# A change to a kernel

A Trainium2 kernel in raw Bass. Each change is traced through the code before it is run; then its result is given, and at the end why.

## The inputs

From the reference program:

~~~python
D_MODEL = 1024
BATCH = 1
SEQ = 512
DEPTH = 1
HEAD_DIM = 64
NSA_HEADS = 8
NSA_KV_GROUPS = 2
SWA_HEADS = 8
SWA_KV_GROUPS = 2
FOX_HEADS = 8
MIX_WIDTH = 8 * HEAD_DIM
N_BRANCH = 3
Q_BLOCK = 128
CMP_LEN = 32
CMP_STRIDE = 16
CMP_HIDDEN = 256
SLC_LEN = 64
SLC_TOPK = 8
NSA_WINDOW = 256
SWA_WINDOW = 128
N_BUCKETS = 32
MAX_DISTANCE = 128
D_FF = 256 * ((8 * D_MODEL // 3 + 255) // 256)
CONV_WIDTH = 3
RMS_EPS = 1e-6
NEG_INF = -1e30
FORCE_SCORE = 1e9
N_QK_GAINS = 6
KV_A = NSA_KV_GROUPS * HEAD_DIM
KV_B = SWA_KV_GROUPS * HEAD_DIM
IN_SPLITS = (
    ('a_q', NSA_HEADS * HEAD_DIM), ('a_kc', KV_A), ('a_vc', KV_A), ('a_ks', KV_A), ('a_vs', KV_A),
    ('a_kw', KV_A), ('a_vw', KV_A), ('a_gate', NSA_HEADS * 3),
    ('b_q', SWA_HEADS * HEAD_DIM), ('b_k', KV_B), ('b_v', KV_B),
    ('c_q', FOX_HEADS * HEAD_DIM), ('c_k', FOX_HEADS * HEAD_DIM), ('c_v', FOX_HEADS * HEAD_DIM),
    ('c_f', FOX_HEADS),
    ('merge', N_BRANCH * D_MODEL),
)
DEPTH_2 = 2
def setup_inputs(seed=0):
    out = dict(first_inputs(seed))
    for name, value in second_inputs(seed + 1).items():
        if name != "x":
            out[name + "_2"] = value
    return out
def setup_inputs(seed=0):
    import zlib
    import numpy as np
    out = dict(_drawn_inputs(seed))
    spreads = {}
    factors = {'qk_gain': 2.922,
     'sinks': 7.727,
     'conv_b': 3.78,
     'b_ada_2': 2.752,
     'q_scale_2': 8.0,
     'k_scale_2': 8.0,
     'sgu_ln_g_2': 25.069,
     'sgu_ln_b_2': 25.059,
     'b_spatial_2': 25.528,
     'w_branch_a_2': 3.224}
    for name, (base, spread) in spreads.items():
        noise = np.random.default_rng([zlib.crc32(name.encode()), seed]).standard_normal(out[name].shape)
        drawn = base * np.exp(spread * noise) if base else spread * noise
        out[name] = jnp.asarray(drawn.astype(out[name].dtype))
    for name, factor in factors.items():
        out[name] = (out[name] * factor).astype(out[name].dtype)
    return out
~~~

## The kernel

This version passes the check below. Parts that the changes do not touch are left out, as marked.

~~~python
from contextlib import ExitStack
import numpy as np
import concourse.bass as bass
from concourse import mybir
F32 = mybir.dt.float32
R32 = mybir.dt.float32r
ACT = mybir.ActivationFunctionType
ALU = mybir.AluOpType
AX = mybir.AxisListType
P = 128
T = 512
TT = T // P
D = 1024
DK = D // P
HD = 64
# ... lines 16 to 24 left out
LAYERS = 2
# ... lines 26 to 30 left out
SMALL = 4 * DK + 2
# ... lines 32 to 41 left out
    ident = np.eye(P, dtype=np.float32)
    block = ((p // HD) == (c // HD)).astype(np.float32)
# ... lines 44 to 75 left out
    before = (np.arange(P)[:, None] < np.arange(P)[None, :]).astype(np.float32)
    count = np.broadcast_to(np.arange((T // P + 1) * P, dtype=np.float32), (P, (T // P + 1) * P))
# ... lines 78 to 83 left out
    side = np.arange(P) // HD
    n_rows = 2 * MAX_NORMED
    norm = np.zeros((P, NORM_W), np.float32)
# ... lines 87 to 94 left out
        self.sem, self.n, self.eng = sem, 0, eng
# ... lines 96 to 99 left out
class Program:
    def __init__(self, nc, dram):
        self.nc, self.dram, self.previous, self.stages = nc, dram, None, 0
    def sb(self, ctx, name, shape, dtype=F32):
        return ctx.enter_context(self.nc.sbuf_tensor(f"{name}_{self.stages}", shape, dtype))
    def ps(self, ctx, name, shape):
        return ctx.enter_context(self.nc.psum_tensor(f"{name}_{self.stages}", shape, F32))
    def stage(self, *names, pool_dma=()):
        return Stage(self, names, pool_dma)
# ... lines 109 to 114 left out
        self.prog, self.names, self.pool_dma = prog, names + pool_dma, pool_dma
# ... lines 116 to 120 left out
        self.block = nc.Block()
        block = self.block.__enter__()
        before = self.prog.previous
        if before is not None and before.sems:
            @block.sync
            def _(sp):
                for name, sem in zip(before.names, before.sems):
                    if name not in before.pool_dma:
                        sp.sem_clear(sem)
        if before is not None and before.pool_dma:
            @block.gpsimd
            def _(pool):
                for name, sem in zip(before.names, before.sems):
                    if name in before.pool_dma:
                        pool.dma_reset(range(sem.num, sem.num + 1))
                        pool.sem_clear(sem)
# ... lines 137 to 147 left out
        self.loaded = [ctx.enter_context(prog.nc.semaphore(f"weights_loaded_{i}")) for i in range(slots)]
# ... lines 149 to 158 left out
    def slot(self, c, k, n, at=0):
        return self.mem[:, c % self.slots, at:at + k * n].rearrange("p (k n) -> p k n", k=k)
    def run_ahead(self, sp, end):
        for c in range(self.issued, min(end + self.slots, len(self.chunks))):
            if c >= self.slots:
                sp.wait_ge(self.used, c - self.slots + 1)
            for at, k, n, part, src in self.chunks[c]:
                sp.dma_start(self.slot(c, k, n, at)[part], src).then_inc(self.loaded[c % self.slots], 16)
        self.issued = max(self.issued, min(end + self.slots, len(self.chunks)))
# ... lines 168 to 172 left out
class Split:
    SEMS = ("hi_ready", "lo_ready", "piece_used")
    BUFFERS = 3
    def __init__(self, prog, ctx, ring, pieces):
        self.ring, self.pieces = ring, pieces
        self.hi = prog.sb(ctx, "pieces_hi", [P, self.BUFFERS, 4, P], R32)
        self.lo = prog.sb(ctx, "pieces_lo", [P, self.BUFFERS, 4, P], R32)
# ... lines 180 to 183 left out
        chunk, view, leaves = self.pieces[i]
# ... lines 185 to 189 left out
        chunk, view, leaves = self.pieces[i]
        dve.wait_ge(s["hi_ready"], i + 1)
        hi, lo = [self.like(view, x[:, i % self.BUFFERS, :, :]) for x in (self.hi, self.lo)]
# ... lines 193 to 204 left out
class Modulation:
    def __init__(self, prog, ctx, cond, first, end, buffers):
        self.buffers = buffers
        self.prog, self.cond, self.first, self.end = prog, cond, first, end
# ... lines 209 to 211 left out
        self.bank = prog.ps(ctx, "ada_sums", [P, 4 * (end - first)])
        self.loaded = [ctx.enter_context(prog.nc.semaphore(f"ada_loaded_{first}_{i}")) for i in range(self.buffers)]
        self.row = ctx.enter_context(prog.nc.semaphore(f"ada_row_{first}"))
        self.summed = ctx.enter_context(prog.nc.semaphore(f"ada_summed_{first}"))
# ... lines 216 to 251 left out
        cols = slice(4 * self.first, 4 * self.end)
        with prog.stage("biased") as (block, s):
            @block.tensor
            def _(pe):
                self.sum_columns(pe, self.all_rows)
            @block.vector
            def _(dve):
                dve.wait_ge(self.summed, self.end - self.first)
                dve.tensor_tensor(mod[:, cols], self.bank[:, :], small[:, cols], ALU.add).then_inc(s["biased"], 1)
                if self.end == ADA * LAYERS:
                    dve.wait_ge(s["biased"], 1)
                    for l in range(LAYERS):
                        for scale in (SCALE1, SCALE2):
                            part = mod[:, 6 * DK * l + scale:6 * DK * l + scale + DK]
                            dve.tensor_scalar(part, part, 1.0, None, ALU.add)
        with prog.stage("none") as (block, s):
            @block.sync
            def _(sp):
                for sem in self.loaded + [self.row, self.summed]:
                    sp.sem_clear(sem)
def split_pair(prog, ctx):
    return [prog.sb(ctx, name, [P, DK, T], R32) for name in ("h_hi", "h_lo")]
def split_tiles(prog, src, hi, lo):
    with prog.stage("hi_ready") as (block, s):
        @block.scalar
        def _(act):
            for k in range(src.shape[1]):
                act.copy(hi[:, k, :], src[:, k, :]).then_inc(s["hi_ready"], 1)
        @block.vector
        def _(dve):
            for k in range(src.shape[1]):
                dve.wait_ge(s["hi_ready"], k + 1)
                dve.tensor_tensor(lo[:, k, :], src[:, k, :], hi[:, k, :].bitcast(F32), ALU.subtract)
def rows(w, k=DK):
    return w.rearrange("(k p) n -> p k n", p=P)
def vectors(prog, ring, groups, also=()):
    nc = prog.nc
    with ExitStack() as ctx:
        lines = prog.sb(ctx, "lines", [P, len(groups), P])
        bank = prog.ps(ctx, "lines_turned", [P, len(groups), P])
        with prog.stage("loaded", "also_loaded", "turned") as (block, s):
            @block.sync
            def _(sp):
                for i, (dst, views) in enumerate(groups):
                    for at, count, cols, view in views:
                        sp.dma_start(lines[at:at + count, i, cols], view).then_inc(s["loaded"], 16)
                for dst, src in also:
                    sp.dma_start(dst, src).then_inc(s["also_loaded"], 16)
                if ring:
                    ring.run_ahead(sp, 0)
                if also:
                    sp.wait_ge(s["also_loaded"], 16 * len(also))
            @block.tensor
            def _(pe):
                pe.wait_ge(s["loaded"], 16 * sum(len(views) for dst, views in groups))
                for i, (dst, views) in enumerate(groups):
                    n = dst.shape[-1]
                    last = pe.transpose(bank[:, i, 0:n], lines[0:n, i, :], prog.ident[0:n, 0:n])
                last.then_inc(s["turned"], 1)
            @block.vector
            def _(dve):
                dve.wait_ge(s["turned"], 1)
                for i, (dst, views) in enumerate(groups):
                    dve.tensor_copy(dst, bank[:, i, 0:dst.shape[-1]])
def as_rows(view):
    return view.rearrange("(k p) -> k p", p=P)
ALL, LEFT, RIGHT = slice(0, P), slice(0, HD), slice(HD, P)
# ... lines 319 to 322 left out
        root = prog.sb(ctx, "root", [P, T])
        rstd = prog.sb(ctx, "rstd", [P, T])
# ... lines 325 to 327 left out
            def _(act):
                for k in range(DK):
                    if k >= 2:
                        act.wait_ge(s["summed"], k - 1)
                    act.activation(sq[:, k % 2, :], src[:, k, :], ACT.Square).then_inc(s["squared"], 1)
                act.wait_ge(s["summed"], DK)
                act.activation(root[:, :], total[:, :], ACT.Sqrt, bias=prog.eps[:, 0:1],
                               scale=1.0 / D).then_inc(s["root_ready"], 1)
            @block.tensor
            def _(pe):
                for k in range(DK):
                    pe.wait_ge(s["squared"], k + 1)
                    pe.matmul(total[:, :], prog.ones[:, :], sq[:, k % 2, :], start=(k == 0),
                              stop=(k == DK - 1)).then_inc(s["summed"], 1)
            @block.vector
            def _(dve):
                dve.wait_ge(s["root_ready"], 1)
                dve.reciprocal(rstd[:, :], root[:, :]).then_inc(s["rstd_ready"], 1)
                dve.wait_ge(s["rstd_ready"], 1)
                for k in range(DK):
                    dve.scalar_tensor_tensor(out=dst[:, k, :], in0=src[:, k, :], scalar=gain[:, k:k + 1],
                                             in1=rstd[:, :], op0=ALU.mult, op1=ALU.mult)
def transpose_tiles(prog, jobs, pieces=1):
# ... lines 351 to 358 left out
            def _(pe):
                for j, (sources, dst) in enumerate(jobs):
                    if j >= 4:
                        pe.wait_ge(s["emptied_dve"] if j % 2 == 0 else s["emptied_act"], (j - 4) // 2 + 1)
                    for i, src in enumerate(sources):
                        last = pe.transpose(banks[:, j % 4, i * P:(i + 1) * P], src, prog.ident[:, :])
                    last.then_inc(s["turned"], 1)
            @block.vector
            def _(dve):
                for j in range(0, len(jobs), 2):
                    dve.wait_ge(s["turned"], j + 1)
                    dve.tensor_copy(jobs[j][1], bank(j)).then_inc(s["emptied_dve"], 1)
            @block.scalar
            def _(act):
                for j in range(1, len(jobs), 2):
                    act.wait_ge(s["turned"], j + 1)
                    act.copy(jobs[j][1], bank(j)).then_inc(s["emptied_act"], 1)
# ... lines 376 to 380 left out
        last = 0
# ... lines 382 to 391 left out
def project_heads(prog, ring, tiles, h, end, normed, turned, tables=(), forget=None, sinks=None):
# ... lines 393 to 397 left out
        root = prog.sb(ctx, "root", [n_rows, T])
        rstd = prog.sb(ctx, "rstd", [n_rows, T])
        gather = prog.gather
# ... lines 401 to 411 left out
        made = [BiasTables(prog, ctx, line, dst, group, reach, i) for i, (dst, group, reach) in enumerate(tables)]
        side = prog.stage(*Split.SEMS, "emptied_dve", "emptied_act", "squared", "summed", "root_ready", "rstd_ready",
                          "spread_ready", "normed", "turned", "kept", *BiasTables.names(len(made)), *Forget.SEMS,
                          "sinks_loaded")
# ... lines 416 to 431 left out
                def _(pool):
                    forget.clear_rows(pool, s)
# ... lines 434 to 547 left out
        self.prog, self.tables, self.group, self.order = prog, tables, group, order
        self.width = tables.shape[2]
        self.first = 1 + (H + 2) * order
# ... lines 551 to 568 left out
        view = scratch[:, P - 1:P - 1 + P * (L_TAB - 1)].rearrange("h (p c) -> p h c", c=L_TAB - 1)
# ... lines 570 to 593 left out
class Forget:
    SEMS = ("bias_loaded", "logs_ready", "rows_clear", "rows_step")
    def __init__(self, prog, ctx, f, left, right):
        self.prog, self.f, self.left, self.right = prog, f, left, right
# ... lines 598 to 605 left out
    def logs(self, act, s, step):
# ... lines 607 to 617 left out
        elif step == 3:
            act.wait_ge(s["logs_ready"], 3)
            act.activation(work[:, 1, :], work[:, 1, :], ACT.Ln, bias=1.0).then_inc(s["logs_ready"], 1)
    def rows(self, dve, s, step):
        work, left, right, minus, prog = self.work, self.left, self.right, self.minus, self.prog
        if step == 0:
            dve.wait_ge(s["logs_ready"], 4)
            dve.wait_ge(s["rows_clear"], 2)
            dve.scalar_tensor_tensor(out=work[:, 2, :], in0=work[:, 0, :], scalar=0.0, in1=work[:, 1, :], op0=ALU.min,
                                     op1=ALU.subtract).then_inc(s["rows_step"], 1)
# ... lines 628 to 631 left out
        elif step == 2:
            dve.wait_ge(s["rows_step"], 2)
            dve.tensor_copy(left[HD:HD + H, :], left[0:H, :]).then_inc(s["rows_step"], 1)
        elif step in (3, 4):
# ... lines 636 to 638 left out
            dve.tensor_scalar(minus[hi, :], left[lo, :], -1.0, None, ALU.mult).then_inc(s["rows_step"], 1)
# ... lines 640 to 649 left out
def attention(prog, units, oT):
    nc = prog.nc
    with ExitStack() as ctx:
# ... lines 653 to 661 left out
        with prog.stage("scores_ready", "logits_ready", "probs_ready", "scaled", "turned_ready", "probsT_ready",
# ... lines 663 to 666 left out
            def _(pe):
# ... lines 668 to 686 left out
                def weigh(p):
                    x = units[2 * p]
                    m, cols = x["tile"]
# ... lines 690 to 710 left out
            def _(act):
                def exponentials(u):
# ... lines 713 to 718 left out
                    act.activation(prob[:, u % 6, 0:x["n"]], prob[:, u % 6, 0:x["n"]], ACT.Exp,
                                   bias=low[:, u % 8:u % 8 + 1], scale=-1.0,
# ... lines 721 to 735 left out
            def _(dve):
                link = Chain(s["dve_step"], dve)
                def logits(u):
# ... lines 739 to 743 left out
                    bias = prog.zeros[:, 0:x["n"]] if x["bias"] is None else x["bias"]
# ... lines 745 to 747 left out
                def scale(u):
# ... lines 749 to 774 left out
def unit(q, k, n, v, tile, opens, closes, bias=None, extra=None, sink=None, minus_sink=None, factor=None, first=True,
         last=True):
# ... lines 777 to 780 left out
def first_chunks(d):
# ... lines 782 to 787 left out
    def add(name, *parts):
        out.setdefault(name, len(chunks))
        at, listed = 0, []
        for view in parts:
            k, n = view.shape[1], view.shape[2]
            listed.append((at, k, n, ALL, view))
# ... lines 794 to 809 left out
                rows(wb[b], 4)[:, :, m * P:(m + 1) * P])
    for m in range(2):
        add("w_out", wo[:, :, m * 512:(m + 1) * 512])
    for part in range(2):
        for m in range(part * FH, (part + 1) * FH, 2):
            cols = slice(m * P, min(m + 2, (part + 1) * FH) * P)
            add(f"ffn_{part}", wg[:, :, cols], wu[:, :, cols])
# ... lines 817 to 822 stand in the diff
    with ExitStack() as ctx:
        ada_small = prog.sb(ctx, "ada_small", [P, 6 * DK * LAYERS + DK])
        pos = late[:, 0:32].rearrange("p (w l) -> p w l", w=2)
        cond = ada_small[:, 6 * DK * LAYERS:6 * DK * LAYERS + DK]
        ring = Ring(prog, ctx, chunks, 3, 32 * P)
        small = prog.sb(ctx, "small", [P, 6 + 2 * DK + 4 * FT])
        at_norm, at_taps = 6, 6 + 2 * DK
        gains = small[:, 0:6]
        norm_mix, norm_ffn = small[:, at_norm:at_norm + DK], small[:, at_norm + DK:at_taps]
        conv_w = small[:, at_taps:at_taps + 3 * FT].rearrange("p (i f) -> p i f", i=3)
        conv_b = small[:, at_taps + 3 * FT:at_taps + 4 * FT]
        with ExitStack() as mixers:
            oT = prog.sb(mixers, "oT", [P, 3, 4, T])
            h = split_pair(prog, mixers)
            heads = mixers.enter_context(ExitStack())
# ... lines 838 to 853 stand in the diff
                     (at_taps + 3 * FT, FT, ALL, as_rows(d["conv_b"][0]))]
                    + [(at_taps + i * FT, FT, ALL, as_rows(d["conv_w"][0, i])) for i in range(3)])
            second = (ada_small[:, :], [(6 * DK * l, 6 * DK, ALL, as_rows(d["b_ada_2"][l])) for l in range(LAYERS)]
                      + [(6 * DK * LAYERS, DK, ALL, as_rows(d["c_2"][0]))])
            third = (late[:, :],
                     [(16 * which, 16, ALL, d["cmp_pos"][0, which].rearrange("(l two) d -> l (two d)", two=2))
                      for which in range(2)]
                     + [(32 + l * SMALL + i * DK, DK, ALL, as_rows(d[name][l])) for l in range(LAYERS) for i, name in
# ... lines 862 to 885 stand in the diff
                mixer_b(prog, ring, at, h, oT, gains, tables_b)
            mixer_c(prog, ring, at, h, oT, gains)
            heads.close()
            with ExitStack() as merged:
                ada = Modulation(prog, merged, cond, 0, ADA_MERGE, 2)
                y = [prog.sb(merged, name, [P, DK, T], R32) for name in ("y_hi", "y_lo")]
                merge_branches(prog, ring, at["merge"], h, oT, y, 3, ada)
                residual_product(prog, ring, at["w_out"], y, xT, ada=ada)
                ada.finish(prog, mod, ada_small)
        with ExitStack() as ffn:
            h = split_pair(prog, ffn)
            with ExitStack() as whole:
                hT = prog.sb(whole, "hT_ffn", [P, DK, T])
                norm_model(prog, xT, norm_ffn, hT)
                split_tiles(prog, hT, *h)
            ada = Modulation(prog, ffn, cond, ADA_MERGE, ADA * LAYERS, 3)
            for part in range(2):
                conv_ffn(prog, ring, at, part, h, xT, conv_w, conv_b, ada)
            ada.finish(prog, mod, ada_small)
        with prog.stage("none") as (block, s):
            @block.sync
            def _(sp):
                ring.clear(sp)
WHOLE = slice(0, T)
def feature_tiles(ring, chunk, stride, start, dst):
    w = ring.slot(chunk, DK, stride)
    return [(chunk, w[:, :, start + i * P:start + (i + 1) * P], [(ALL, WHOLE, dst[:, i, :])])
            for i in range(dst.shape[1])]
def twin_tiles(ring, chunk, stride, start, dst, shifted=False):
# ... lines 915 to 923 left out
def mixer_a(prog, ring, at, h, oT, gains, pos, tables_b):
    nc, d = prog.nc, prog.dram
    with ExitStack() as ctx:
# ... lines 927 to 953 left out
        for m in range(H // 2):
            for t in range(TT):
                tile = (m, slice(t * P, (t + 1) * P))
                for branch in range(3):
                    for h in (2 * m, 2 * m + 1):
                        g, side = h // 4, half(h)
# ... lines 960 to 963 left out
                        if branch == 0:
                            n = (t + 1) * P
                            units.append(unit(query, kT[side, 0, g, 0:n], n,
                                              [(P, v_tok[:, j, g * HD:(g + 1) * HD]) for j in range(t + 1)], tile,
                                              bias=tables[:, h, T - n:T], factor=gate, **ends))
                        elif branch == 1:
                            j0 = max(0, t - 2)
                            n = (t + 1 - j0) * P
                            units.append(unit(query, kT[side, 1, g, j0 * P:j0 * P + n], n,
                                              [(P, w_tok[:, j, g * HD:(g + 1) * HD]) for j in range(j0, t + 1)], tile,
                                              bias=near[:, h, :] if t >= 2 else tables[:, h, T - n:T], factor=gate,
                                              **ends))
                        else:
                            n = 7 + 8 * t
                            first = 415 - P * t
                            units.append(unit(query, kcT[side, g, 0:n], n, [(n, vc[0:n, g, :])], tile,
                                              bias=tables[:, h, first:first + 16 * (n - 1) + 1:16],
                                              factor=factors[:, h:h + 1] if t == 0 else gate, **ends))
        attention(prog, units, oT[:, 0, :, :])
def compress(prog, ring, at, cT, kcT, vc, pos, gain, tables, near, w_tok, factors):
    nc, d = prog.nc, prog.dram
    with ExitStack() as ctx:
# ... lines 986 to 993 left out
        root = prog.sb(ctx, "root", [n_rows, 2 * N_CMP])
        rstd = prog.sb(ctx, "rstd", [n_rows, 2 * N_CMP])
        total = prog.ps(ctx, "total", [P, T])
        with prog.stage("loaded", "window_ready", "hidden_ready", "gelu_ready", "keys_made", "out_ready", "keys_ready",
                        "squared", "summed", "root_ready", "rstd_ready", "spread_ready") as (block, s):
            @block.sync
            def _(sp):
                for which in range(2):
                    sp.dma_start(w2[:, which, :, :], rows(d["cmp_w2"][0, which], 2)).then_inc(s["loaded"], 16)
                ring.run_ahead(sp, at["cmp_w1"] + 2)
            @block.tensor
            def _(pe):
                pe.wait_ge(s["loaded"], 32)
# ... lines 1007 to 1027 left out
                first = n_rows - 2
# ... lines 1029 to 1041 left out
            def _(dve):
# ... lines 1043 to 1059 left out
                dve.reciprocal(rstd[:, :], root[:, :]).then_inc(s["rstd_ready"], 1)
# ... lines 1061 to 1066 left out
            def _(act):
# ... lines 1068 to 1076 left out
                act.activation(root[:, :], total[0:n_rows, 0:2 * N_CMP], ACT.Sqrt, bias=prog.eps[0:n_rows, 0:1],
                               scale=1.0 / HD).then_inc(s["root_ready"], 1)
# ... lines 1079 to 1138 left out
def merge_branches(prog, ring, c0, h, oT, y, n_branch, ada=None):
# ... lines 1140 to 1147 left out
        whole = [oT[:, m // 4, m % 4, :] for m in range(DK)]
# ... lines 1149 to 1161 left out
            def _(sp):
                ring.run_ahead(sp, c0 + n)
# ... lines 1164 to 1254 left out
def residual_product(prog, ring, c0, y, xT, factor=None, ada=None):
# ... lines 1256 to 1265 left out
            def _(sp):
                ring.run_ahead(sp, c0 + 2)
            @block.tensor
            def _(pe):
                for m in range(DK):
                    if m >= 4:
                        pe.wait_ge(s["added"], m - 3)
                    for half in range(2):
                        split.product(pe, s, 2 * m + half, banks[:, m % 4, :], *y, 4 * half, half == 0, half == 1)
                    if ada:
                        ada.sum_columns(pe, ADA_B + ADA_C * (m - 1))
            @block.scalar
            def _(act):
                for i in range(2 * DK):
                    if ada and i % 2 == 0:
                        ada.load(act, ADA_B + ADA_C * (i // 2 - 1))
                    split.round(act, s, i)
# ... lines 1283 to 1322 left out
                def _(sp):
                    ring.run_ahead(sp, c0 + (FH + 1) // 2)
                @block.tensor
                def _(pe):
                    for m in range(FH):
                        for j, bank in enumerate((gate_ps, up_ps)):
                            if m >= 2:
                                pe.wait_ge(s["conv_ready"] if j == 0 else s["hid_ready"], m - 1)
                            for half in range(2):
                                split.product(pe, s, 4 * m + 2 * j + half, bank[:, m % 2, :], h_hi, h_lo, 4 * half,
                                              half == 0, half == 1)
                        ada.sum_columns(pe, ada_up + ADA_D * (m - 1))
# ... lines 1335 to 1413 left out
                def _(sp):
                    ring.run_ahead(sp, c1 + DK // 2)
                @block.tensor
                def _(pe):
                    for m in range(DK):
                        if m >= 4:
                            pe.wait_ge(s["added"], m - 3)
                        for j, k in enumerate(starts):
                            split.product(pe, s, n * m + j, banks[:, m % 4, :], hid_hi, hid_lo, k, j == 0, j == n - 1)
                        ada.sum_columns(pe, ada_down + ADA_D * (m - 1))
                @block.scalar
                def _(act):
                    for i in range(n * DK):
                        if i % n == 0:
                            ada.load(act, ada_down + ADA_D * (i // n - 1))
                        split.round(act, s, i)
# ... lines 1430 to 1445 left out
EXPERTS, TOP, GROUPS, TOP_GROUPS = 64, 8, 8, 4
# ... lines 1447 to 1459 left out
        at, listed = 0, []
        for view in parts:
# ... lines 1462 to 1479 left out
class Experts:
    WHOLE, FIRST, SECOND = range(3)
# ... lines 1482 to 1563 left out
        whole = prog.sb(ctx, "h_whole", [P, 2, T])
        vT = prog.sb(ctx, "vT_s", [P, T])
        sq = prog.sb(ctx, "squares", [P, 2, T])
        root = prog.sb(ctx, "root", [n_rows, T])
        rstd = prog.sb(ctx, "rstd", [n_rows, T])
        turned_sin = prog.sb(ctx, "rotated", [P, T])
        affine = prog.sb(ctx, "affine", [P, 2, SGU])
        stats = prog.sb(ctx, "stats", [P, TT, 6])
        moments = prog.sb(ctx, "moments", [P, TT, 4])
# ... lines 1573 to 1591 left out
        gains = [qk[:, 1:2]] + [qk[:, 0:1]] * 4
# ... lines 1593 to 1611 left out
            def _(pool):
                pool.memset(prog.zeros[:, :], 0.0)
# ... lines 1614 to 1825 left out
            def _(sp):
                sp.dma_start(w_s[:, :, :], d["w_spatial_2"][l].rearrange("g i j -> i g j")).then_inc(s["loaded"], 16)
                sp.dma_start(b_s[:, :], d["b_spatial_2"][l]).then_inc(s["loaded"], 16)
                sp.dma_start(pairs[:, :], d["cst_pairs"]).then_inc(s["loaded"], 16)
# ... lines 1830 to 1851 left out
            def _(act):
                for j in range(2):
                    act.wait_ge(s["turned"], j + 1)
                    act.copy(w_sT[:, 4 * j:4 * j + 4, :].rearrange("p g i -> p (g i)"), turned[:, j, :]).then_inc(s["w_ready"], 1)
# ... lines 1856 to 1872 left out
        hT = prog.sb(ctx, "hT_e", [P, DK, T])
# ... lines 1874 to 1877 left out
        stats = prog.sb(ctx, "stats", [P, TT, 2, 6])
        moments = prog.sb(ctx, "moments", [P, TT, 2])
        root = prog.sb(ctx, "root", [P, TT])
        rstd = prog.sb(ctx, "rstd", [P, TT, 2])
# ... lines 1882 to 1884 left out
        groups = prog.sb(ctx, "group_scores", [P, TT, 2 * GROUPS])
# ... lines 1886 to 1898 left out
        cols = prog.sb(ctx, "cols", [P, 20])
# ... lines 1900 to 1902 left out
        before, index = prog.before, prog.index
# ... lines 1904 to 1919 left out
            def _(pool):
                pool.memset(passes.x[:, :, :], 0.0).then_inc(s["cleared"], 1)
                last_token = pool.to_reg(T - 1)
                pool.wait_ge(s["cleared"], 1)
                pool.wait_ge(s["stored"], 16)
                for b in range(2):
                    pool.wait_ge(s["read_noted"], b + 1)
                    pool.sem_inc(s["go"], 1)
                    passes.gather(prog, pool, b, last_token).then_inc(passes.gathered[b], 16)
            @block.sync
            def _(sp):
                for j in range(2):
                    sp.dma_start(shared_up[:, j, :, :], rows(experts.shared[j])).then_inc(s["shared_loaded"], 16)
                sp.dma_start(shared_down[:, :, :], rows(experts.shared[2], 2)).then_inc(shared_down_loaded, 16)
                sp.wait_ge(s["h_copied"], 2 * TT)
                sp.dma_start(d["tokens"].rearrange("(t p) n -> p t n", p=P), h_tok[:, :, :]).then_inc(s["stored"], 16)
                sp.wait_ge(s["plan_ready"], 1)
                experts.first_loads(sp, plan)
                sp.wait_ge(s["stored"], 16)
# ... lines 1939 to 1945 left out
                def back(k):
                    if k >= 2:
                        pe.wait_ge(s["x_made"], k - 1)
                    for t in range(TT):
                        last = pe.transpose(banks[:, k % 2, t * P:(t + 1) * P], rows_hat[:, t, k * P:(k + 1) * P],
                                            prog.ident[:, :])
                    last.then_inc(s["back_made"], 1)
# ... lines 1953 to 2201 left out
def routed_experts(prog, experts, passes, seat, info, plan, base):
    nc, d = prog.nc, prog.dram
    with ExitStack() as ctx:
# ... lines 2205 to 2207 left out
        xT = prog.sb(ctx, "x_turned", [P, 2, DK, P])
# ... lines 2209 to 2217 left out
        with prog.stage("matched", "found", "noted", "read_noted", "turned", "copied_dve", "copied_act",
# ... lines 2219 to 2379 left out
            def _(act):
                def copy(r, b):
                    j = 2 * r + b
                    act.wait_ge(s["turned"], j + 1)
                    if past(r, 1):
                        all_waited(act, up_made[b], r)
                    act.copy(xT[:, b, 4:8, :].rearrange("p k n -> p (k n)"), turn_ps[:, 1, :]).then_inc(s["copied_act"], 1)
                def silu(r, b):
# ... lines 2388 to 2391 left out
                    act.activation(gated[:, b, :], up_ps[:, b, 0:FF], ACT.Silu).then_inc(s["silu_ready"], 1)
                def copy_hidden(r, b):
# ... lines 2394 to 2397 left out
                    act.copy(hidT[:, b, :], hid_ps[:, 0:FF]).then_inc(s["hid_copied"], 1)
                def weigh(r, b):
# ... lines 2400 to 2404 left out
                    act.activation(y[:, b, 512:1024], y_ps[:, 1, :], ACT.Copy,
                                   scale=share[:, bass.ds(j, 1)]).then_inc(s["y_act"], 1)
# ... lines 2407 to 2429 left out
            def _(dve):
# ... lines 2431 to 2444 left out
                def copy(r, b):
                    j = 2 * r + b
                    dve.wait_ge(s["turned"], j + 1)
                    if past(r, 1):
                        all_waited(dve, up_made[b], r)
                    dve.tensor_copy(xT[:, b, 0:4, :].rearrange("p k n -> p (k n)"),
                                    turn_ps[:, 0, :]).then_inc(s["copied_dve"], 1)
# ... lines 2452 to 2503 left out
def combine(prog, shared_down, hid, shared_loaded, xT, factor, gain, shift, rows_of_norm, out):
# ... lines 2505 to 2507 left out
    with ExitStack() as ctx:
        rows_sb = prog.sb(ctx, "rows_sb", [P, 2 * TT, half_r, D])
        rows_hat = prog.sb(ctx, "rows_hat", [P, 2, D])
        stats = prog.sb(ctx, "stats", [P, TT, 2, 6])
        moments = prog.sb(ctx, "moments", [P, TT, 2])
        root = prog.sb(ctx, "root", [P, TT])
        rstd = prog.sb(ctx, "rstd", [P, TT, 2])
# ... lines 2515 to 2518 left out
        with prog.stage(*[f"loaded_{j}" for j in range(2 * TT)], "halved", "paired", "turned", "updated", "rows_made",
# ... lines 2520 to 2546 left out
            def _(pe):
# ... lines 2548 to 2562 left out
                def forward(t):
                    if t >= 1:
                        pe.wait_ge(s["normalised"], 2 * t)
                    for m in range(DK):
                        pe.wait_ge(s["updated"], DK * t + m + 1)
                        last = pe.transpose(banks[:, 4 + m // 4, (m % 4) * P:(m % 4 + 1) * P], xT[:, m, tile(t)],
                                            prog.ident[:, :])
                        if m % 4 == 3:
                            last.then_inc(s["rows_made"], 1)
                def back(t):
                    if out is not None:
                        return
                    for m in range(DK):
# ... lines 2576 to 2579 left out
                        last = pe.transpose(banks[:, 6 + m // 4, (m % 4) * P:(m % 4 + 1) * P],
                                            rows_hat[:, t % 2, m * P:(m + 1) * P], prog.ident[:, :])
                        if m % 4 == 3:
                            last.then_inc(s["backed"], 1)
                pe.wait_ge(shared_loaded, 16)
                shared(0)
                shared(1)
                add(0, 0)
                add(0, 1)
                for t in range(1, TT):
# ... lines 2590 to 2598 stand in the diff
            def _(act):
                for t in range(TT):
                    act.wait_ge(s["moments_ready"], t + 1)
                    act.activation(root[:, t:t + 1], moments[:, t, 1:2], ACT.Sqrt,
                                   bias=prog.ln_eps[:, 0:1]).then_inc(s["root_ready"], 1)
                    act.wait_ge(s["offset_ready"], t + 1)
                    if out is not None and t >= 2:
                        act.wait_ge(s["finished"], t - 1)
                    for side in range(2):
                        act.activation(rows_hat[:, t % 2, side * 512:(side + 1) * 512], banks[:, 4 + side, :],
                                       ACT.Identity, bias=rstd[:, t, 1:2],
                                       scale=rstd[:, t, 0:1]).then_inc(s["normalised"], 1)
                    if out is None:
                        for m in range(DK if t < TT - 1 else 4):
                            if m % 4 == 0:
                                act.wait_ge(s["backed"], 2 * t + m // 4 + 1)
                            act.activation(xT[:, m, tile(t)], banks[:, 6 + m // 4, (m % 4) * P:(m % 4 + 1) * P],
                                           ACT.Identity, bias=shift[:, m:m + 1],
                                           scale=gain[:, m:m + 1]).then_inc(s["applied"], 1)
            def finish_rows(eng, t, scaled, finished, n):
                eng.wait_ge(s["normalised"], 2 * t + 2)
                eng.tensor_tensor(done_rows[:, t, :], rows_hat[:, t % 2, :], norm_rows[:, 0, :],
                                  ALU.mult).then_inc(s[scaled], 1)
                eng.wait_ge(s[scaled], n)
                eng.tensor_tensor(done_rows[:, t, :], done_rows[:, t, :], norm_rows[:, 1, :],
# ... lines 2624 to 2626 left out
                def _(pool):
                    pool.wait_ge(s["norm_loaded"], 32)
                    for t in range(TT - 1):
                        finish_rows(pool, t, "scaled", "finished", t + 1)
            @block.vector
            def _(dve):
# ... lines 2633 to 2639 left out
                def update(t):
                    for m in range(DK):
                        if m % 4 == 0:
                            dve.wait_ge(s["turned"], DK * (2 * t + 1) + m + 4)
                        dve.scalar_tensor_tensor(out=xT[:, m, tile(t)], in0=sums(t, m), scalar=factor[:, m:m + 1],
                                                 in1=xT[:, m, tile(t)], op0=ALU.mult, op1=ALU.add).then_inc(s["updated"], 1)
                def row_stats(t):
                    for side in range(2):
                        dve.wait_ge(s["rows_made"], 2 * t + side + 1)
                        dve.bn_stats(stats[:, t, side, :], banks[:, 4 + side, :]).then_inc(s["stats_ready"], 1)
                    dve.wait_ge(s["stats_ready"], 2 * t + 2)
                    dve.bn_aggr(moments[:, t, :],
                                stats[:, t, :, :].rearrange("p a n -> p (a n)")).then_inc(s["moments_ready"], 1)
                def row_scale(t):
                    dve.wait_ge(s["moments_ready"], t + 1)
                    dve.wait_ge(s["root_ready"], t + 1)
                    dve.reciprocal(rstd[:, t, 0:1], root[:, t:t + 1]).then_inc(s["rstd_ready"], 1)
                    dve.wait_ge(s["rstd_ready"], t + 1)
                    dve.scalar_tensor_tensor(out=rstd[:, t, 1:2], in0=moments[:, t, 0:1], scalar=-1.0,
                                             in1=rstd[:, t, 0:1], op0=ALU.mult, op1=ALU.mult).then_inc(s["offset_ready"], 1)
# ... lines 2660 to 2684 left out
        prog.before, prog.count, prog.index, prog.limits, prog.steps, prog.behind, prog.absent, prog.turns = [
            lists[:, sum(LISTS[0:i]):sum(LISTS[0:i + 1])] for i in range(len(LISTS))]
# ... lines 2687 to 2701 left out
                    prog.gather = prog.sb(heads, "gather", [P, SELECT_2])
                    prog.rope = prog.sb(heads, "rope", [P, 2 * T + P])
                    prog.zeros = prog.sb(heads, "zeros", [P, T])
# ... lines 2705 to 2717 left out
                    def _(sp):
                        ring.clear(sp)
# ... lines 2720 to 2735 left out
                    def _(sp):
                        experts.clear(sp)
                    @block.gpsimd
                    def _(pool):
                        passes.clear(pool)
# ... lines 2741 to 2746 left out
                    def _(sp):
                        sp.sem_clear(shared_loaded)
def build(nc, dram, out):
    prog = Program(nc, dram)
    dram["scratch"] = nc.dram_tensor("scratch", [H, P * L_TAB], F32, kind="Internal").ap()
    dram["tokens"] = nc.dram_tensor("tokens", [T, D], F32, kind="Internal").ap()
    dram["results"] = nc.dram_tensor("results", [T * TOP, D], F32, kind="Internal").ap()
    with ExitStack() as ctx:
        square = prog.sb(ctx, "square", [P, CST_W])
        prog.ones = prog.sb(ctx, "ones", [P, P])
        prog.eps = prog.sb(ctx, "eps", [P, 1])
        prog.ln_eps = prog.sb(ctx, "ln_eps", [P, 1])
        prog.ident = square[:, IDENT:IDENT + P]
        prog.block_ones = square[:, BLOCK:BLOCK + P]
        prog.window = square[:, WIN:WIN + P]
        prog.causal = square[:, CAUSAL:CAUSAL + T]
        prog.seen = square[:, SEEN:SEEN + 1]
        prog.fox = square[:, FOXSEL:FOXSEL + H]
        xT = prog.sb(ctx, "xT", [P, DK, T])
        with prog.stage("loaded") as (block, s):
            @block.sync
            def _(sp):
                sp.dma_start(square[:, :], dram["cst_square"]).then_inc(s["loaded"], 16)
                sp.wait_ge(s["loaded"], 16)
            @block.gpsimd
            def _(pool):
                pool.memset(prog.ones[:, :], 1.0)
                pool.memset(prog.eps[:, :], RMS_EPS)
                pool.memset(prog.ln_eps[:, :], LN_EPS)
        mod = prog.sb(ctx, "all_mod", [P, 6 * DK * LAYERS])
        late = prog.sb(ctx, "late", [P, 32 + LAYERS * SMALL])
# ... lines 2778 to 2789 left out
    arrays, dram = {}, {}
# ... lines 2791 to 2794 left out
        dram[name] = nc.dram_tensor(f"in_{name}_dram", a.shape, mybir.dt.from_np(a.dtype), kind="ExternalInput").ap()
# ... lines 2796 to 2798 left out
~~~

## The check

Each version is built for the chip and then run in the instruction-level simulator with its race detector on. The run must end, and the outputs must be finite and agree with the reference within bounds. A version can fail by a data race, a semaphore race, a deadlock, NaN or inf, wrong values, a read of memory that it has not written, or a refusal by the build. The simulator fills memory that was never written with NaN and refuses most reads of bytes that still belong to an earlier tile.

## Change 1, to the kernel above

~~~diff
--- before.py
+++ after.py
@@ -817,6 +817,126 @@
         for m in range(DK // 2):
             add(f"w_down_{part}", wd[:, part * FH:(part + 1) * FH, m * 256:(m + 1) * 256])
     return chunks, out
+def opening(prog, ring, x_tok, xT, h, groups, gains, norm, late, cond):
+    nc, d = prog.nc, prog.dram
+    hi, lo = h
+    with ExitStack() as ctx:
+        lines = prog.sb(ctx, "lines", [P, len(groups), P])
+        diag = prog.sb(ctx, "diagonals", [P, TT, P])
+        stats = prog.sb(ctx, "stats", [P, TT, 2, 6])
+        moments = prog.sb(ctx, "moments", [P, TT, 2])
+        mean_square = prog.sb(ctx, "mean_square", [P, TT])
+        root = prog.sb(ctx, "root", [P, TT + 1])
+        rstd = prog.sb(ctx, "rstd", [P, TT])
+        lines_ps = prog.ps(ctx, "lines_turned", [P, len(groups), P])
+        x_ps = prog.ps(ctx, "x_turned", [P, 3, T])
+        h_ps = prog.ps(ctx, "h_turned", [P, 4, T])
+        def load_lines(eng, s, i):
+            for at, count, cols, view in groups[i][1]:
+                eng.dma_start(lines[at:at + count, i, cols], view).then_inc(s[f"lines_{i}"], 16)
+        with prog.stage("x_0", "x_1", "x_2", "x_3", "gather_loaded", "lines_0", "lines_1", "lines_2", "lines_turned",
+                        "small_made", "ada_made", "late_made", "stats_made", "moments_made", "square_made", "root_made", "rstd_made",
+                        "diag_made", "x_made", "h_made", "x_copied_act", "x_copied_dve", "hi_made",
+                        "lo_made") as (block, s):
+            @block.sync
+            def _(sp):
+                for t in range(TT):
+                    sp.dma_start(x_tok[:, t, :], d["x"][0, t * P:(t + 1) * P, :]).then_inc(s[f"x_{t}"], 16)
+                ring.run_ahead(sp, 0)
+                load_lines(sp, s, 1)
+                load_lines(sp, s, 2)
+                sp.dma_start(prog.gather[:, :], d["cst_norm"]).then_inc(s["gather_loaded"], 16)
+                sp.wait_ge(s["gather_loaded"], 16)
+            @block.gpsimd
+            def _(pool):
+                pool.memset(prog.zeros[:, :], 0.0)
+            @block.tensor
+            def _(pe):
+                def turn_lines(i):
+                    pe.wait_ge(s[f"lines_{i}"], 16 * len(groups[i][1]))
+                    n = groups[i][0].shape[-1]
+                    pe.transpose(lines_ps[:, i, 0:n], lines[0:n, i, :], prog.ident[0:n, 0:n]).then_inc(s["lines_turned"], 1)
+                def turn_x(k):
+                    if k >= 3:
+                        j = k - 3
+                        pe.wait_ge(s["x_copied_dve"] if j % 2 else s["x_copied_act"], j // 2 + 1)
+                    for t in range(TT):
+                        if k == 0:
+                            pe.wait_ge(s[f"x_{t}"], 16)
+                        last = pe.transpose(x_ps[:, k % 3, t * P:(t + 1) * P], x_tok[:, t, k * P:(k + 1) * P], prog.ident[:, :])
+                    last.then_inc(s["x_made"], 1)
+                def scale_x(k):
+                    if k >= 4:
+                        pe.wait_ge(s["lo_made"], k - 3)
+                    for t in range(TT):
+                        if k == 0:
+                            pe.wait_ge(s["diag_made"], t + 1)
+                        last = pe.matmul(h_ps[:, k % 4, t * P:(t + 1) * P], x_tok[:, t, k * P:(k + 1) * P], diag[:, t, :],
+                                         start=True, stop=True)
+                    last.then_inc(s["h_made"], 1)
+                for k in range(3):
+                    turn_x(k)
+                turn_lines(0)
+                for k in range(DK):
+                    scale_x(k)
+                    if k + 3 < DK:
+                        turn_x(k + 3)
+                turn_lines(1)
+                turn_lines(2)
+            @block.scalar
+            def _(act):
+                load_lines(act, s, 0)
+                for t in range(TT):
+                    act.wait_ge(s["square_made"], t + 1)
+                    act.activation(root[:, t:t + 1], mean_square[:, t:t + 1], ACT.Sqrt,
+                                   bias=prog.eps[:, 0:1]).then_inc(s["root_made"], 1)
+                for k in range(DK):
+                    if k % 2 == 0:
+                        act.wait_ge(s["x_made"], k + 1)
+                        act.copy(xT[:, k, :], x_ps[:, k % 3, :]).then_inc(s["x_copied_act"], 1)
+                    if k == 0:
+                        act.wait_ge(s["small_made"], 1)
+                    act.wait_ge(s["h_made"], k + 1)
+                    act.activation(hi[:, k, :], h_ps[:, k % 4, :], ACT.Copy, scale=norm[:, k:k + 1]).then_inc(s["hi_made"], 1)
+                act.wait_ge(s["ada_made"], 1)
+                act.activation(cond, cond, ACT.Silu)
+            @block.vector
+            def _(dve):
+                for t in range(TT):
+                    dve.wait_ge(s[f"x_{t}"], 16)
+                    for side in range(2):
+                        dve.bn_stats(stats[:, t, side, :],
+                                     x_tok[:, t, side * 512:(side + 1) * 512]).then_inc(s["stats_made"], 1)
+                    dve.wait_ge(s["stats_made"], 2 * t + 2)
+                    dve.bn_aggr(moments[:, t, :], stats[:, t, :, :].rearrange("p a n -> p (a n)")).then_inc(s["moments_made"], 1)
+                    dve.wait_ge(s["moments_made"], t + 1)
+                    dve.scalar_tensor_tensor(out=mean_square[:, t:t + 1], in0=moments[:, t, 0:1], scalar=moments[:, t, 0:1],
+                                             in1=moments[:, t, 1:2], op0=ALU.mult, op1=ALU.add).then_inc(s["square_made"], 1)
+                for t in range(TT):
+                    dve.wait_ge(s["root_made"], t + 1)
+                    dve.reciprocal(rstd[:, t:t + 1], root[:, t:t + 1]).then_inc(s["rstd_made"], 1)
+                    dve.wait_ge(s["rstd_made"], t + 1)
+                    dve.tensor_scalar(diag[:, t, :], prog.ident, rstd[:, t:t + 1], None, ALU.mult).then_inc(s["diag_made"], 1)
+                def keep_lines(i, made):
+                    dve.wait_ge(s["lines_turned"], i + 1)
+                    dve.tensor_copy(groups[i][0], lines_ps[:, i, 0:groups[i][0].shape[-1]]).then_inc(s[made], 1)
+                keep_lines(0, "small_made")
+                dve.wait_ge(s["small_made"], 1)
+                for g in (0, 2, 4):
+                    dve.tensor_scalar(gains[:, g:g + 1], gains[:, g:g + 1], HD ** -0.5, None, ALU.mult)
+                for k in range(DK):
+                    if k % 2:
+                        dve.wait_ge(s["x_made"], k + 1)
+                        dve.tensor_copy(xT[:, k, :], x_ps[:, k % 3, :]).then_inc(s["x_copied_dve"], 1)
+                    dve.wait_ge(s["hi_made"], k + 1)
+                    dve.scalar_tensor_tensor(out=lo[:, k, :], in0=h_ps[:, k % 4, :], scalar=norm[:, k:k + 1],
+                                             in1=hi[:, k, :].bitcast(F32), op0=ALU.mult, op1=ALU.subtract).then_inc(s["lo_made"], 1)
+                keep_lines(1, "ada_made")
+                keep_lines(2, "late_made")
+                dve.wait_ge(s["late_made"], 1)
+                for l in range(LAYERS):
+                    q_scale = late[:, 32 + l * SMALL + 4 * DK:32 + l * SMALL + 4 * DK + 1]
+                    dve.tensor_scalar(q_scale, q_scale, HD ** -0.5, None, ALU.mult)
 def first_block(prog, xT, mod, late):
     nc, d = prog.nc, prog.dram
     chunks, at = first_chunks(d)
@@ -838,16 +958,6 @@
             prog.gather = prog.sb(heads, "gather", [P, NORM_W])
             prog.zeros = prog.sb(heads, "zeros", [P, T])
             x_tok = oT[:, 0:2, :, :].rearrange("p a b n -> p (a b n)").rearrange("p (t n) -> p t n", t=TT)
-            with prog.stage("loaded") as (block, s):
-                @block.sync
-                def _(sp):
-                    for t in range(TT):
-                        sp.dma_start(x_tok[:, t, :], d["x"][0, t * P:(t + 1) * P, :]).then_inc(s["loaded"], 16)
-                    sp.dma_start(prog.gather[:, :], d["cst_norm"]).then_inc(s["loaded"], 16)
-                    sp.wait_ge(s["loaded"], 16 * TT + 16)
-                @block.gpsimd
-                def _(pool):
-                    pool.memset(prog.zeros[:, :], 0.0)
             first = (small[:, 0:at_taps + 4 * FT],
                     [(0, 6, LEFT, d["qk_gain"][0]), (0, 6, RIGHT, d["qk_gain"][0]),
                      (at_norm, DK, ALL, as_rows(d["norm_mix"][0])), (at_norm + DK, DK, ALL, as_rows(d["norm_ffn"][0])),
@@ -862,24 +972,7 @@
                         enumerate(("ln1_g_2", "ln1_b_2", "ln2_g_2", "ln2_b_2"))]
                      + [(32 + l * SMALL + 4 * DK + i, 1, cols, d[name][l:l + 1, :]) for l in range(LAYERS)
                         for i, name in enumerate(("q_scale_2", "k_scale_2")) for cols in (LEFT, RIGHT)])
-            vectors(prog, ring, [first, second, third])
-            with prog.stage("none") as (block, s):
-                @block.vector
-                def _(dve):
-                    for g in (0, 2, 4):
-                        dve.tensor_scalar(gains[:, g:g + 1], gains[:, g:g + 1], HD ** -0.5, None, ALU.mult)
-                    for l in range(LAYERS):
-                        q_scale = late[:, 32 + l * SMALL + 4 * DK:32 + l * SMALL + 4 * DK + 1]
-                        dve.tensor_scalar(q_scale, q_scale, HD ** -0.5, None, ALU.mult)
-                @block.scalar
-                def _(act):
-                    act.activation(cond, cond, ACT.Silu)
-            transpose_tiles(prog, [([x_tok[:, t, m * P:(m + 1) * P] for t in range(TT)], xT[:, m, :])
-                                   for m in range(DK)])
-            with ExitStack() as whole:
-                hT = prog.sb(whole, "hT", [P, DK, T])
-                norm_model(prog, xT, norm_mix, hT)
-                split_tiles(prog, hT, *h)
+            opening(prog, ring, x_tok, xT, h, [first, second, third], gains, norm_mix, late, cond)
             with ExitStack() as biased:
                 tables_b = prog.sb(biased, "tables_b", [P, H, 256])
                 mixer_a(prog, ring, at, h, oT, gains, pos, tables_b)
@@ -2590,9 +2683,9 @@
                     add(t, 0)
                     forward(t - 1)
                     add(t, 1)
-                    back(t - 1)
                     if t + 1 < TT:
                         shared(t + 1)
+                    back(t - 1)
                 forward(TT - 1)
                 back(TT - 1)
             @block.scalar
~~~

### Trace

1. The diff, hunk by hunk.
 - Hunk 1 adds `opening`. Its PSUM tensors are `lines_ps` [P,3,128], `x_ps` [P,3,512] and `h_ps` [P,4,512]. It adds SBUF `lines`, `diag`, `stats`, `moments`, `mean_square`, `root` and `rstd`, 24 semaphores, and work on all five engines.
 - Hunk 2 removes the stage that loaded `x_tok` and `prog.gather` and cleared `prog.zeros`.
 - Hunk 3 removes `vectors`, the gain and Silu stage, `transpose_tiles`, `norm_model` and `split_tiles`, and calls `opening`.
 - Hunk 4 moves `back(t - 1)` behind `shared(t + 1)` on the tensor queue of `combine`.

2. Space. In PSUM, `lines_ps` is 1536 B, `x_ps` 6144 B and `h_ps` 8192 B. That is 1 + 3 + 4 = 8 banks when each tensor starts on a bank. Do they start on one? `Modulation` allocates `[P, 4 * (end - first)]` and stays live beside `banks[:, m % 4, :]`, whose products are 512 columns wide, so aligned starts are what that code relies on. SBUF shrinks: `hT` (16 KiB) and `norm_model`'s scratch go, while about 4 KiB arrives.

3. Removed waits and first writers.
 - `x_tok` was covered by `s["loaded"]`. Now each quarter has `x_0` to `x_3`, each waited at its full 16 by the tensor engine (k == 0) and by the vector engine.
 - `gather` is waited by sync at 16 before the block ends.
 - `zeros` is written in the stage and not read in it.
 - Eps, ones and ident come from `build`'s first stage.
 - `load_lines` gives each group its own semaphore, waited at `16 * len(groups[i][1])`: 8 views, so 128, for group 0; 3, so 48, for group 1; 2 + 8 + 8 = 18, so 288, for group 2.
 - Widths are 6 + 16 + 88 = 110, 104 and 100, all within 128. The rows are those the old `vectors` turned, so no unwritten row enters.

4. Statistics. Per t, two `bn_stats` of 512 columns feed `bn_aggr` behind `stats_made >= 2t+2`. The mean square is mean·mean + var behind `moments_made >= t+1`. Scalar adds eps and takes the root behind `square_made`. Vector inverts behind `root_made`, waits for `rstd_made`, and writes `diag`. The product `x_tok.T @ diag` scales each token's column by its rstd, so the value is the RMS norm. `hi` is that product times `norm`, and `lo` is the same product minus `hi`.

5. Legality. `ACT.Copy` with a per-partition `scale` is already used in `weigh`. The vector operation for `lo` has one PSUM tensor input, `h_ps`; `hi` is in SBUF. Pool touches only SBUF. Both matmul operands are fp32, each output slice is 512 B inside one bank, and every one starts and stops its own group. The written-bits are cleared without touching the neighbouring slice's data.

6. Ring of `x_ps`, 3 banks. `turn_x(3)` reuses bank 0 and waits for `x_copied_act >= 1` (j = 0). `turn_x(4)` waits for `x_copied_dve >= 1` (j = 1). `turn_x(7)` waits for `x_copied_act >= 3`, the copy of k = 4. The counts match the copies. Simultaneous copies of k and k+1 sit in different banks.

7. Ring of `h_ps`, 4 banks. `scale_x(4)` waits for `lo_made >= 1` and `scale_x(7)` for `>= 4`. Each `lo(k)` follows `hi_made >= k+1`, so both readers of the bank are finished and never read it together.

8. Can the queues lock? Scalar issues group 0's loads before any wait, and roots need only vector statistics. Tensor reaches `turn_lines(0)` without needing a copy. Vector makes the diagonals, then `small_made`. Scalar copies x 0, then makes `hi(0)`. Vector makes `lo(0)` and copies x 1, which frees `turn_x(4)`. At k = 4, `scale_x(4)` needs `lo(0)`, already obtainable. At k = 7 the last banks drain the same way. No cycle appears.

9. In-place edits. `gains` is scaled behind `small_made >= 1` in columns 0 to 5, while scalar reads `norm` from column 6 on. `cond` gets Silu behind `ada_made`, and `q_scale` is scaled behind `late_made`. The bytes are disjoint or ordered.

10. The bank of `lines_ps`. Its three groups lie at bytes 0, 512 and 1024 of one 2 KiB bank. Could a turn write it while vector reads it? For group 0: `turn_lines(1)` comes after `scale_x(7)`, whose `lo_made >= 4` follows `keep_lines(0)`, and vector waited on `small_made`. That pair is ordered.

11. For group 1: tensor runs `turn_lines(1)`, incrementing `lines_turned` to 2, then `turn_lines(2)`, whose only wait is `pe.wait_ge(s["lines_2"], 288)`. Vector runs `keep_lines(1)` behind `lines_turned >= 2` and reads bytes 512 to 927 of every partition. The transpose for group 2 writes bytes 1024 to 1423 of all partitions in the same bank. No semaphore goes either way between this read and this write. The old `vectors` incremented `turned` once, after the last transpose, so no reader could start early.

12. Does other work separate the pair? Vector must finish `lo(7)` first, which usually gives `turn_lines(2)` time. But `lines_2` is 18 DMAs queued behind the ring's weight chunks, and may land after `lines_1`. Tensor then stands in `turn_lines(2)` while vector is already able to copy group 1. The Trainium skill's PSUM page says a TensorE write and a VectorE read of one bank and quadrant at once is a collision even at disjoint columns, and wants guarding by bank. The bytes themselves do not overlap, so a check purely by address would let it go.

13. `combine`. `shared(t + 1)` now precedes `back(t - 1)`. `back` increments `backed` and uses banks 6 and 7; `forward` uses 4 and 5. The bodies of `shared` and `add` are left out. The printed `forward(t - 1)` has already waited for every update of tile t-1. Scalar's wait on `backed` is only served later. No fault shows in the printed lines.

14. Weighing. Rings, counts, first writers and arithmetic close. One fault remains: the write of `turn_lines(2)` against the read of `keep_lines(1)` in one PSUM bank, unordered. It needs either a detector that judges by bank and ordering or an unlucky arrival, so it is likely rather than certain. The forecast is a data race of the PSUM-bank kind, with a pass the close alternative.

Verdict before the run: it fails with a data race (chance of passing: 47 in 100).

### Result

The version failed with a data race.

~~~text
PsumBankConflict: PSUM bank conflict (core 0): DVE READ(lines_turned_1) and the earlier PE WRITE(lines_turned_1) both use PSUM bank 0, partitions 0-31, and nothing orders them: the earlier instruction is PE instruction #67 and engine DVE is only synchronized with PE instructions through #66.
Prior Instruction I-199 :  PE Matmult wait:S[lines_2_2]>=288 out=[dt.float32@lines_turned_1_set+256:[[384, 128], [1, 100]]] in=[dt.float32@square_0_set:[[905, 100], [1, 100]], dt.float32@lines_1_set+256:[[384, 100], [1, 128]]] start_tensor_calc=True stop_tensor_calc=True is_transpose=True tile_size=(128, 128) tile_position=(0, 0)  update:S[lines_turned_2]++1
Current Instruction I-322 : DVE TensorCopy wait:S[lines_turned_2]>=2 out=[dt.float32@ada_small_1_set:[[104, 128], [1, 104]]] in=[dt.float32@lines_turned_1_set+128:[[384, 128], [1, 104]]]  update:S[ada_made_2]++1
~~~

## Trying a fix

Step 11 found this fault. The prior I-199 is PE's `turn_lines(2)`, whose only wait is `lines_2` >= 288; the current I-322 is DVE's `keep_lines(1)`, behind `lines_turned` >= 2. DVE knows PE through #66, and the write is #67. PE must await `ada_made` first.

~~~diff
--- before.py
+++ after.py
@@ -883,4 +883,5 @@
                         turn_x(k + 3)
                 turn_lines(1)
+                pe.wait_ge(s["ada_made"], 1)
                 turn_lines(2)
             @block.scalar
~~~

The copy of group 1 increments `ada_made` on completion, so group 2's transpose now follows the read of the bank. That copy needs only `lines_turned` >= 2, which `turn_lines(1)` supplies, so the wait closes no cycle. Group 0's pair is ordered by `lo_made`, and no turn follows group 2. Counts and space stay as they were. The remaining risk is the reordered `shared` and `back` in `combine`, whose left-out lines the first run may not have reached. Chance of passing: 84 in 100.

The patched version passed the check.

The run confirms the added wait; the patched version was not run on a chip. It cures the fault and gives up the overlap of group 1's copy with group 2's transpose. "PE must await `ada_made`" is too strong: `keep_lines(1)` could await all three turns. "That copy needs only `lines_turned` >= 2" omits `lo(7)`, ahead of it in DVE's queue; `lo(7)` waits for scalar's `hi(7)`, and the tensor work behind both is work that PE issues before the new wait, so still no cycle closes. `combine`'s reorder passed, untested alone.

## Why change 1 failed

The deciding rule is on the PSUM page of the Trainium skill: accesses by two engines to one bank and quadrant must be ordered, even when the bytes are disjoint. The earlier `vectors` was protected by one increment of `turned`, after its last transpose. A run on a chip could go wrong when the accesses overlap in time: that page gives `PSUM_COLLISION` and wrong read data. The failed version was not run on a chip.

The trace in hindsight. The forecast was right, and step 11 decided it. Recounted: bytes 512 to 927 and 1024 to 1423, 3 and 18 views giving 48 and 288, and 24 semaphores all hold. The result settles the doubt in steps 12 and 14 about a check "purely by address": this one judges by bank and by ordering, so no unlucky arrival was needed. Step 10's ordered pair agrees with the message, which names group 1's read instead. Step 13 rested on left-out lines for `shared` and `add`; the failure did not test it, and the patched version passed with that reorder in place. Step 2's bank-aligned starts were an inference, and the message names bank 0 only.

To carry over. When one final semaphore increment is split into one per transpose, check every reader against the later TensorE writes in the same PSUM bank and 32-partition quadrant, not only against the columns it reads.
